# A change to a kernel

A Trainium2 kernel in raw Bass. Each change is traced through the code before it is run; then its result is given, and at the end why.

## The inputs

From the reference program:

~~~python
D_MODEL = 1024
BATCH = 1
SEQ = 256
DEPTH = 2
HEAD_DIM = 64
RET_HEADS = 4
FOX_HEADS = 4
RWKV_HEADS = 4
RET_W = RET_HEADS * HEAD_DIM
FOX_W = FOX_HEADS * HEAD_DIM
RWKV_W = RWKV_HEADS * HEAD_DIM
RET_CHUNK = 128
FOX_BLOCK = 128
ROPE_BASE = 10000.0
DECAY_LORA = 64
AAA_LORA = 64
GATE_LORA = 128
N_BRANCH = 3
D_FF = -(-(8 * D_MODEL) // (3 * 256)) * 256
NORM_EPS = 1e-6
RET_GN_EPS = 1e-5
RWKV_GN_EPS = 64e-5
RET_COLS = 4 * RET_W
FOX_COLS = 3 * FOX_W + FOX_HEADS
RWKV_COLS = 3 * RWKV_W + DECAY_LORA + AAA_LORA + GATE_LORA
GATE_COLS = N_BRANCH * D_MODEL
IN_COLS = RET_COLS + FOX_COLS + RWKV_COLS + GATE_COLS
GRID_W = 64
NQ_A = 4
NKV_A = 2
NQ_B = 4
NKV_B = 2
NH_C = 4
NQ_D = 4
NKV_D = 2
DIFF_DIM = HEAD_DIM // 2
BRANCH_W = 4 * HEAD_DIM
D_MIX = 4 * BRANCH_W
D_IN = (2 * NQ_A + 2 * NKV_A) * HEAD_DIM + (2 * NQ_B + 2 * NKV_B) * HEAD_DIM + 4 * NH_C * HEAD_DIM + (2 * NQ_D + 2 * NKV_D) * 2 * DIFF_DIM
Q_BLOCK = 128
WINDOW = 128
NA_KH = 8
NA_KW = 16
EPS = 1e-6
def setup_inputs(seed=0):
    out = dict(first_inputs(seed))
    for name, value in second_inputs(seed + 1).items():
        if name != "x":
            out[name + "_2"] = value
    return out
def setup_inputs(seed=0):
    import zlib
    import numpy as np
    out = dict(_drawn_inputs(seed))
    spreads = {}
    factors = {'ret_gn': 5.982,
     'fox_q_norm': 8.0,
     'fox_k_norm': 8.0,
     'rwkv_k_k': 8.0,
     'rwkv_k_a': 5.208,
     'rwkv_gn': 5.814,
     'norm_g_2': 6.055,
     'qn_a_2': 8.0,
     'kn_a_2': 8.0,
     'sink_b_2': 8.0,
     'rpb_c_2': 8.0,
     'lam_k1_2': 2.983,
     'lam_q2_2': 6.989,
     'lam_k2_2': 8.0,
     'subln_d_2': 8.0,
     'final_g_2': 2.783}
    for name, (base, spread) in spreads.items():
        noise = np.random.default_rng([zlib.crc32(name.encode()), seed]).standard_normal(out[name].shape)
        drawn = base * np.exp(spread * noise) if base else spread * noise
        out[name] = __import__('jax').numpy.asarray(drawn.astype(out[name].dtype))
    for name, factor in factors.items():
        out[name] = (out[name] * factor).astype(out[name].dtype)
    return out
~~~

## The kernel

This version passes the check below. Parts that the changes do not touch are left out, as marked.

~~~python
from contextlib import ExitStack
import numpy as np
import concourse.bass as bass
from concourse import mybir
F32 = mybir.dt.float32
F32R = mybir.dt.float32r
ALU = mybir.AluOpType
ACT = mybir.ActivationFunctionType
AX = mybir.AxisListType
P = 128
D = 1024
KT = D // P
S = 256
NT = S // P
DEPTH = 2
HD = 64
NH = 4
# ... lines 18 to 112 left out
SPREADS = [*range(2 * DEPTH)]
PAIRED1, PAIRED2 = 10, 12
OUT_PIECES = ((0, 3), (3, 6), (6, 8))
# ... lines 116 to 121 left out
def put(ap, at, n):
    dims = [list(d) for d in ap.ap]
    dims.insert(at, [0, n])
    return bass.AP(tensor=ap.tensor, offset=ap.offset, ap=dims)
class Signal:
    def __init__(self, ctx, nc, name, per, step=1, credit=0):
        self.sem = ctx.enter_context(nc.semaphore(name)) if isinstance(name, str) else name
        self.per, self.step, self.credit = per, step, credit
    def after(self, layer, k):
        return self.sem, layer * (self.per * self.step) + (k + self.credit) * self.step
# ... lines 132 to 134 left out
def build(nc, x_in, w_in, w_fox, lora_w, p_all, w_out, w_gate_up, w_down, cols, vec1, mu, w_in2, w_out2,
          vec2, rpb, tables, out):
    with ExitStack() as ctx:
        def sb(name, shape):
            return ctx.enter_context(nc.sbuf_tensor(name, shape, F32))
        def sig(name, per, step=1, credit=0):
            return Signal(ctx, nc, name, per, step, credit)
        bank = [ctx.enter_context(nc.psum_tensor(f"bank{b}", [P, 512], F32)) for b in range(8)]
# ... lines 143 to 161 left out
        tab, at = {}, 0
# ... lines 163 to 165 left out
        ident = tab["ident"]
        one_col, minus_half, eps6 = (tab["eps"][:, i:i + 1] for i in range(3))
# ... lines 168 to 182 left out
        x_gained = scratch[:, 2048:4096].rearrange("p (k s) -> p k s", k=KT)
        squares = scratch[:, 10752:12800].rearrange("p (k s) -> p k s", k=KT)
        root = sb("root", [P, S])
# ... lines 186 to 200 left out
        wo_high = [nc.alloc_sbuf_tensor_at(f"out_high{q}", [P, 2, D], F32R, offset=o)
                   for q, o in enumerate((scratch_at + 4 * 12288, scratch_at, scratch_at + 4 * 7168, yT_at))]
        wo_low = [nc.alloc_sbuf_tensor_at(f"out_low{q}", [P, 2, D], F32R, offset=ring_at + 8192 * SLOT1[26 + q]) for q in range(4)]
# ... lines 204 to 211 left out
        a_split = [split(f"act_split{b}", scratch_at + 4 * at_, 512) for b, at_ in enumerate((8192, 10752))]
        def passes(a, b):
            return (a[0], b[0]), (a[0], b[1]), (a[1], b[0])
        sumsq = small[:, 2:4]
        rstd_x = small[:, 4:6]
# ... lines 217 to 231 left out
        def goes_on(first, per):
            return Signal(ctx, nc, first.sem, per, first.step, credit=DEPTH * first.per)
        class Norm:
            def __init__(self):
                self.high, self.low, self.sq = (sig(f"norm_{n}", 4) for n in ("high", "low", "squares"))
                self.folded, self.summed, self.sums, self.root, self.diag, self.spread, self.spread_out = \
                    (sig(f"norm_{n}", 1) for n in ("folded", "summed", "sums", "root", "diag", "spread", "spread_out"))
        norms = Norm()
        in_hi = sig("in_high_done", 23)
        in_hi2 = goes_on(in_hi, G2)
        in_lo = sig("in_low_done", 23)
        in_lo2 = goes_on(in_lo, G2)
        x_saved = sig("x_saved", 1, 16)
        x_back = sig("x_back", 1, 16)
        x_saved2, x_back2 = goes_on(x_saved, 1), goes_on(x_back, 1)
# ... lines 247 to 254 left out
        f_gain = sig("f_weights_scaled", 1)
        f_full = sig("f_full", 1)
        f_part = sig("f_part", 1)
        f_parted = sig("f_parted", 1)
# ... lines 259 to 272 left out
        fox_sp = sig("fox_sp", 1)
# ... lines 274 to 277 left out
        fox_aug = sig("fox_aug", 1)
        fox_tp = sig("fox_tp", 4)
        fox_qk = sig("fox_qk", 4)
        class Att:
            def __init__(self, tag, items, branches, first=None):
                self.sc = goes_on(first.sc, items) if first else sig(f"{tag}_scored", items)
                self.mx = goes_on(first.mx, items) if first else sig(f"{tag}_maxed", items)
                self.ex = goes_on(first.ex, items) if first else sig(f"{tag}_exped", items)
                self.tp = goes_on(first.tp, 4 * branches) if first else sig(f"{tag}_ptrans", 4 * branches)
                self.pt = goes_on(first.pt, 4 * branches) if first else sig(f"{tag}_pcopied", 4 * branches)
                self.y = goes_on(first.y, branches) if first else sig(f"{tag}_y", branches)
                self.nm = goes_on(first.nm, 12) if first else sig(f"{tag}_normed", 4)
# ... lines 290 to 362 left out
        b_full = goes_on(g_full, G2)
        b_out = goes_on(g_out, G2)
        b_ss = goes_on(rk_ss, 1)
        b_rs = goes_on(rk_rs, 1)
        b_lam = goes_on(ret_eg, 1)
        b_lame = sig("b_act", 2)
        b_rot = goes_on(rt_msk, 3)
        b_tp = goes_on(rt_p, 8)
        b_qk = goes_on(rt_akc, 8)
        b_gT = goes_on(rt_hc, 3)
        b_dss = goes_on(fox_ss, 1)
        b_drs = goes_on(fox_rstd, 1)
        b_eg = goes_on(rt_yc, 4)
        b_mix = goes_on(rt_pc, 4)
        b_mtp = goes_on(rt_q, 4)
        b_mT = goes_on(rw_cum, 3)
        o2_hi = goes_on(rt_T, 4)
        o2_lo = goes_on(rt_s, 8)
        mx_hi = goes_on(rt_txc, 4)
        mx_lo = goes_on(rt_rqc, 4)
        rpb_in = sig("rpb_in", 1, 16)
# ... lines 384 to 390 stand in the diff
        r_qk = carve(5120, 1024)[0]
        r_st, r_c = carve(0, 1536, 512)
        r_qkT = r_qk.rearrange("p (a i s) -> p a i s", a=2, i=2)
        r_sT = r_st.rearrange("p (h s) -> p h s", h=NH)
        fx, f_sp, f_c = (st[:, 400 + 8 * i:408 + 8 * i].rearrange("p (t h) -> p t h", t=NT) for i in range(3))
        f_n = carve(10752, 1024)[0]
        f_qa, f_ka = (a.rearrange("p (t h c) -> p t h c", t=NT, h=NH) for a in carve(2048, 528, 528))
# ... lines 398 to 434 left out
        def rows_of(half):
            return slice(half * HD, half * HD + HD)
        corners = [(0, 0), (1, 0), (0, 1), (1, 1)]
        def head_cols(t, i, o=0, n=HD):
            c = t * W4 + (2 * i + o) * HD
            return slice(c, c + n)
# ... lines 441 to 444 left out
        bias = carve(6656, 2048)[0].rearrange("p (t h s) -> p t h s", t=NT, h=NH)
# ... lines 446 to 455 left out
        o2_high = [nc.alloc_sbuf_tensor_at(f"out2_high{q}", [P, 2, D], F32R, offset=scratch_at + 4 * (4608 + 2048 * q)) for q in range(2)]
        o2_high += [nc.alloc_sbuf_tensor_at("out2_high2", [P, 2, D], F32R, offset=scratch_at + 4 * 2560), o2_high[0]]
        o2_low = [nc.alloc_sbuf_tensor_at(f"out2_low{q}", [P, 2, D], F32R, offset=ring_at + 8192 * SLOT2[G2 + q]) for q in range(4)]
# ... lines 459 to 469 left out
        def _(sp):
# ... lines 471 to 479 left out
            for l in range(DEPTH):
                ll = slice(l, l + 1)
                for n in range(len(IN_STARTS)):
                    free = [g_full.after(l, n - 3)] if n >= 4 else [ffn_before(l, n)] if l else []
                    if l == 0 and n == 0:
                        half = slice(0, 1024)
                        load([first_half_in], [], 0, ring[:, 0, half], tile(w_in[ll, 0])[:, half])
                        half = slice(1024, 2048)
                        load(ring_in, [], 0, ring[:, 0, half], tile(w_in[ll, 0])[:, half])
                        sp.dma_start(fresh[:, 4:8], x_in[:, 4:8]).then_inc(x_in_b.sem, 16)
                    elif l == 0 and n == 1:
                        half = slice(0, 1024)
                        load([second_half_in], [], 0, ring[:, 1, half], tile(w_in[ll, 1])[:, half])
                        half = slice(1024, 2048)
# ... lines 494 to 498 left out
                    if n == 4:
                        sp.dma_start(vec[:, 0:N_VEC1], vec1[ll].broadcast_to([P, N_VEC1])).then_inc(vec_in.sem, 16)
                        for i, to in enumerate((lora[0:HD, 0, :], lora[HD:P, 0, :], lora[:, 1, :])):
                            sp.dma_start(to, lora_w[ll, i, 0:to.shape[0], :].rearrange("o k n -> (o k) n"))\
                                .then_inc(lora_in.sem, 16)
                        sp.dma_start(w_mu, mu[ll].broadcast_to([P, 1024])).then_inc(mu_in.sem, 16)
                for i, b in enumerate(BRANCHES):
# ... lines 506 to 523 left out
            for l in range(DEPTH):
                ll = slice(l, l + 1)
                for n in range(G2):
# ... lines 527 to 529 left out
                        free = [b_full.after(l, n - 3)]
                    load(ring_in2, free, SLOT2[n], ring[:, SLOT2[n], :], tile(w_in2[ll, n]))
                    if n == 4:
                        sp.wait_ge(*norms.summed.after(2 * DEPTH + l, 1))
                        sp.dma_start(vec[:, 0:N_VEC2], vec2[ll].broadcast_to([P, N_VEC2])).then_inc(vec2_in.sem, 16)
                    if n == 7:
                        sp.dma_start(bias_raw.rearrange("p t h r c -> p (t h r c)"), tile(rpb[ll])).then_inc(rpb_in.sem, 16)
# ... lines 537 to 543 stand in the diff
        @block.tensor
        def _(pe):
            mm, tp = nc.tensor.matmul, nc.tensor.transpose
            def sum_squares(e):
                pe.wait_ge(*norms.folded.after(e, 1))
                for t in range(NT):
                    for c in range(2):
                        sq = squares_mid if e < 2 * DEPTH and e % 2 else squares
                        last = mm(bank[4][:, t * 4:t * 4 + 4], sq[:, c, t * P:(t + 1) * P], tab["ones"][:, 0:4],
                                  start=c == 0, stop=c == 1)
                last.then_inc(norms.summed.sem, 1)
            def spread_roots(e):
                pe.wait_ge(*norms.diag.after(SPREADS.index(e), 1))
                for t in range(NT):
                    last = mm(bank[5][:, t * P:(t + 1) * P], tab["ones"], diag[:, t, :], start=True, stop=True)
                last.then_inc(norms.spread.sem, 1)
            def spread_last():
                pe.wait_ge(*norms.root.after(FINAL, 1))
                for t in range(NT):
                    last = mm(bank[5][:, t * P:(t + 1) * P], rstd_x[:, t:t + 1].broadcast_to([P, P]), ident, start=True, stop=True)
                last.then_inc(norms.spread.sem, 1)
            def split_operands(n, l=None):
                return (in_high[n % 2] if l is None else high2[l][n % 3]), in_low[n % 4]
            def token_major(w, out, t):
                for k in range(KT):
                    h = [v[:, k, t * P:(t + 1) * P] for v in (h_high, x_low)]
                    for i, (a, b) in enumerate(passes(h, [v[:, k, :] for v in w])):
                        last = mm(out, a, b, start=k == 0 and i == 0, stop=k == KT - 1 and i == 2)
                return last
            def half_pair(n, t, e, l=None, blocks=range(4)):
                w = [v[:].rearrange("p k n -> p (k n)").rearrange("p (k n) -> p k n", k=4) for v in split_operands(n, l)]
                for k in blocks:
# ... lines 576 to 579 left out
                    for i, (a, b) in enumerate(passes(h, [v[:, k, :] for v in w])):
# ... lines 581 to 618 left out
            def fill(l, first, end):
                for n in range(first, end):
# ... lines 621 to 624 left out
                    for k in range(4 * k2, 4 * k2 + 4):
                        w = [v[:, k, half * P:(half + 1) * P] for v in split_operands(g)]
                        for i, (a, b) in enumerate(passes(w, (h_high[:, k, :], x_low[:, k, :]))):
# ... lines 628 to 631 left out
            def forget_cols(l):
                pe.wait_ge(*f_gain.after(l, 1))
# ... lines 634 to 637 left out
                last.then_inc(f_part.sem, 1)
            def forget_sums(l):
                pe.wait_ge(*f_parted.after(l, 1))
                for t in range(NT):
                    last = mm(bank[6][:, t * NH:(t + 1) * NH], f_parts[:, t * P:(t + 1) * P], tab["part"], start=True, stop=True)
                last.then_inc(f_full.sem, 1)
            def ret_transposes(l):
# ... lines 645 to 647 left out
                for a in range(2):
                    for i in range(2):
                        for t in range(NT):
                            c = a * W4 + i * P
                            last = tp(bank[(4, 7)[a]][:, i * S + t * P:i * S + (t + 1) * P], r_rot[:, t, c:c + P], ident)
                    last.then_inc(ret_tp.sem, 1)
            def ret_scores(l):
# ... lines 655 to 657 left out
                for i in range(2):
                    qk = [[r_qkT[rows_of(o), a, i, :] for a in range(2)] for o in range(2)]
                    for o, (q, k) in enumerate(qk):
                        mm(bank[4 + 2 * i + o][:, 0:S], k[:, 0:P], q, start=True, stop=True)
                    for o, (q, k) in enumerate(qk):
# ... lines 663 to 674 left out
            def y_transposes(l, b, src, ready, k, done, to):
                pe.wait_ge(*ready.after(l, k))
                for c in range(2):
                    for t in range(NT):
                        last = tp(to[:, c * S + t * P:c * S + (t + 1) * P], src[:, t * W4 + c * P:t * W4 + (c + 1) * P], ident)
                last.then_inc(done.sem, 1)
            def fox_cumsum(l):
                pe.wait_ge(*fox_lf.after(l, 1))
                mm(bank[5][:, 0:NH], tab["tri"], f_sp[:, 0, :], start=True, stop=True)
                mm(bank[5][:, NH:2 * NH], tab["tri"], f_sp[:, 1, :], start=True, stop=False)
                mm(bank[5][:, NH:2 * NH], tab["ones"], f_sp[:, 0, :], start=False, stop=True)\
                    .then_inc(fox_c.sem, 1)
            def fox_transposes(l):
                pe.wait_ge(*fox_aug.after(l, 1))
                pe.sem_inc(passed.sem, 1)
                for a, src in ((0, f_qa), (1, f_ka)):
                    for t in range(NT):
                        for h in range(NH):
                            last = tp(bank[4 + 2 * a + t][0:HD + 2, h * P:(h + 1) * P], src[:, t, h, :], ident)
                        last.then_inc(fox_tp.sem, 1)
            def attention(l, a, i0, b0, items, comps, v, outputs_free=None, causal=False):
# ... lines 696 to 706 left out
                def weigh(h):
# ... lines 708 to 715 left out
                    for kt in range(NT):
                        for t in range(kt if causal else 0, NT):
                            c, i = (kt * NT + t - (kt if causal else 0)) * P, seen(t, causal).start + kt * P
                            last = tp(bank[6][:, c:c + P], w[:, i:i + P], ident)
# ... lines 720 to 744 left out
            def rw_difference(l):
# ... lines 746 to 749 left out
                for t in range(NT):
                    for half in range(2):
                        o, c = bank[4 + 2 * t + half][:], slice(half * 512, half * 512 + 512)
# ... lines 753 to 758 left out
            def rw_lora_transposes(l):
                pe.wait_ge(*rl_s.after(l, 1))
                pe.sem_inc(passed.sem, 1)
                for t in range(NT):
                    s = lo[:, t * W4:(t + 1) * W4]
                    tp(bank[4][:, t * P:(t + 1) * P], s[:, 0:P], ident)
                    last = tp(bank[5][:, t * P:(t + 1) * P], s[:, 2 * HD:W4], ident)
# ... lines 766 to 1160 left out
            def turn(l, base, jobs, ready, nready):
                pe.wait_ge(*ready.after(l, nready))
                for n, pieces in enumerate(jobs):
                    for i, piece in enumerate(pieces):
                        last = tp(bank[4 + n][:, i * P:(i + 1) * P], piece, ident)
                    last.then_inc(b_tp.sem, 1)
            def rows(n, w=HD):
                return slice(n % (P // w) * w, n % (P // w) * w + w)
# ... lines 1169 to 1172 left out
            for l in range(DEPTH):
# ... lines 1174 to 1227 left out
                piece(l, 30, range(4, KT))
                piece(l, 31, range(7))
                y_transposes(l, 3, a_y, b_mix, 4, b_mtp, bank[7])
                piece(l, 31, range(7, KT))
                pe.wait_ge(*mx_hi.after(l, 4))
                piece(l, 32)
# ... lines 1234 to 1242 stand in the diff
        def _(act):
            f = nc.scalar.activation
            def norm(e, source, save=None):
                for j in range(4):
                    act.wait_ge(*x_ready.after(e, j + 1))
                    if e == 0 and j == 0:
                        act.wait_ge(gains_in.sem, 16)
                    for k in (2 * j, 2 * j + 1):
                        last = f(h_high[:, k, :], source[:, k, :], ACT.Copy, scale=gain[:, e, k:k + 1])
                    last.then_inc(norms.high.sem, 1)
                    sq = squares_mid if e < 2 * DEPTH and e % 2 else squares
# ... lines 1254 to 1256 left out
            def sums(e):
                act.wait_ge(*norms.summed.after(e, 1))
                f(sumsq, bank[4][:, 0:8].rearrange("p (t c) -> p t c", t=NT)[:, :, 0], ACT.Copy).then_inc(norms.sums.sem, 1)
            def scaled(to, source, scale):
                for t in range(NT):
                    last = f(to[:, t], source[:, t], ACT.Copy, scale=scale[:, t:t + 1])
                return last
            def in_split2(l, n):
                act.wait_ge(*ring_in2[n % 4].after(l, n // 4 + 1))
                f(high2[l][n % 3][:], ring[:, n % 4, :].rearrange("p (k n) -> p k n", k=KT), ACT.Copy).then_inc(in_hi2.sem, 1)
            def in_split(l, n, slots, done):
                act.wait_ge(*slots[n % 4].after(l, n // 4 + 1))
                f(in_high[n % 2][:], ring[:, n % 4, :].rearrange("p (k n) -> p k n", k=KT), ACT.Copy).then_inc(done.sem, 1)
# ... lines 1270 to 1272 left out
            def out_high(l, q, half=None):
                s = SLOT1[26 + q]
                act.wait_ge(*ring_in[s].after(l, SLOT1[:26 + q].count(s) + 1))
                c = slice(0, 2) if half is None else slice(half, half + 1)
                f(wo_high[q][:, c, :], ring[:, s, :].rearrange("p (k n) -> p k n", k=2)[:, c, :], ACT.Copy).then_inc(wo_hi.sem, 1)
            def merged_high(l, f2):
                act.wait_ge(*mg_out.after(l, 9 + f2))
                f(mT_high[:, 2 * f2:2 * f2 + 2, :], mT[:, 2 * f2:2 * f2 + 2, :], ACT.Copy).then_inc(mt_hi.sem, 1)
            def group(l, g, split=True):
# ... lines 1282 to 1284 left out
                if g == (0 if l else 1):
                    sums(2 * l)
                if g == 1:
                    act.wait_ge(*norms.root.after(2 * l, 1))
                b = bank[g % 4][:].rearrange("p (t c) -> p t c", t=2)
                if g < PAIRED1:
                    if g % 2:
                        to = rw[:, :, (g - 1) * 256:(g + 1) * 256] if g < 4 else rf[:, :, (g - 5) * 256:(g - 3) * 256]
                        for t in range(NT):
                            last = f(to[:, t], bank[(g - 1 + t) % 4][:], ACT.Copy, scale=rstd_x[:, t:t + 1])
                            if g < 4:
                                c = slice((g - 1) * 256, (g + 1) * 256)
                                last = f(rw_high[:, t, c], bank[(g - 1 + t) % 4][:], ACT.Copy, scale=rstd_x[:, t:t + 1])
                        last.then_inc(g_out.sem, 2)
                elif g < 11:
                    scaled(rf[:, :, (g - 4) * 256:(g - 3) * 256], b, rstd_x).then_inc(g_out.sem, 1)
                else:
                    m = 2 * GATE_ORDER[g - 11]
                    f(gate[:, m:m + 2, :], b, ACT.Copy).then_inc(g_out.sem, 1)
                if 11 <= g < 21 and split:
                    in_split(l, g + 2, ring_in, in_hi)
            def gate_tanh(l, i):
                act.wait_ge(*gt_n.after(l, 2 * i + 2))
                g_ = gate[:, 16 - 8 * i:24 - 8 * i, :]
                f(g_, g_, ACT.Tanh, scale=0.5).then_inc(gt.sem, 1)
            def y_copy(l, b, tp_s, to, from_bank, done, scale=1.0):
                act.wait_ge(*tp_s.after(l, b + 1))
                f(to, from_bank[:].rearrange("p (c s) -> p c s", c=2), ACT.Copy, scale=scale).then_inc(done.sem, 1)
            def attention(l, a, i0, b0, comps, source, causal=False, sink=False):
                def exps(n):
# ... lines 1315 to 1320 left out
                    for t in range(NT):
                        i = (i0 + n) * 2 + t
                        c = seen(t, causal)
                        last = f(a_p[:, n % 2, c], source(n)[:, c], ACT.Exp,
                                 bias=nmax[:, i:i + 1], accum_out=psum_[:, i:i + 1])
                    if sink:
                        last = f(st[:, 204 + 2 * n:206 + 2 * n], nmax[:, (i0 + n) * 2:(i0 + n) * 2 + 2], ACT.Exp, bias=v2("sink")[:, n:n + 1])
                    last.then_inc(a.ex.sem, 1)
                def copy(h):
                    act.wait_ge(*a.tp.after(l, b0 + h + 1))
                    w = seen(1, causal).stop
                    f(a_pt[:, h % 2, 0:w], bank[6][:, 0:w], ACT.Copy).then_inc(a.pt.sem, 1)
# ... lines 1333 to 1336 left out
            f(small[:, 10:11], zeros[:, 0:1].bitcast(F32), ACT.Copy)
            act.wait_ge(gains_in.sem, 16)
            def first_high(j):
                act.wait_ge((x_in_s, x_in_b)[j // 2].sem, 16)
                for k in (2 * j, 2 * j + 1):
                    last = f(h_high[:, k, :], fresh[:, k, :], ACT.Copy, scale=gain[:, 0, k:k + 1])
# ... lines 1343 to 1347 left out
            f(in_high[0][:, 0:4, :], first[:, 0:4, :], ACT.Copy).then_inc(first_hi.sem, 1)
            act.wait_ge(*ring_in[0].after(0, 1))
            f(in_high[0][:, 4:8, :], first[:, 4:8, :], ACT.Copy).then_inc(in_hi.sem, 1)
# ... lines 1351 to 1354 left out
            f(in_high[1][:, 0:4, :], second[:, 0:4, :], ACT.Copy).then_inc(first_hi.sem, 1)
            act.wait_ge(*ring_in[1].after(0, 1))
            f(in_high[1][:, 4:8, :], second[:, 4:8, :], ACT.Copy).then_inc(in_hi.sem, 1)
            for j in range(4):
                f(squares[:, 2 * j:2 * j + 2, :], fresh[:, 2 * j:2 * j + 2, :], ACT.Square).then_inc(norms.sq.sem, 1)
            act.dma_start(x_kept, fresh).then_inc(x_saved.sem, 16)
            for l in range(DEPTH):
                group(l, 0)
                group(l, 1)
                act.wait_ge(*f_part.after(l, 1))
                f(f_parts, bank[6][:, 0:S], ACT.Copy).then_inc(f_parted.sem, 1)
                group(l, 2)
                act.wait_ge(*f_full.after(l, 1))
                scaled(fx, bank[6][:, 0:2 * NH].rearrange("p (t h) -> p t h", t=NT), rstd_x).then_inc(f_out.sem, 1)
# ... lines 1369 to 1372 left out
                f(rows4(lo)[:, :, HD:2 * HD], rw[:, :, 3 * W4 + HD:3 * W4 + 2 * HD], ACT.Copy)
                f(rows4(lo)[:, :, 2 * HD:W4], rw[:, :, 3 * W4 + 2 * HD:4 * W4], ACT.Tanh, scale=0.5).then_inc(rl_e.sem, 1)
# ... lines 1375 to 1377 left out
                for i in range(2):
                    last = f(w_lT[:, i, :], bank[4 + i][:, 0:S], ACT.Copy)
# ... lines 1380 to 1382 left out
                f(w_lw_a, w_lw_a, ACT.Tanh, scale=0.5).then_inc(rl_ez.sem, 1)
                act.wait_ge(*rl_mm.after(l, 3))
                f(w_g, bank[4][:], ACT.Copy).then_inc(rl_g.sem, 1)
# ... lines 1386 to 1389 left out
                f(w_em, bank[5][:], ACT.Exp, scale=-1.0)
                f(w_ex, w_t1, ACT.Exp).then_inc(rw_ex.sem, 1)
                act.wait_ge(*rw_fs.after(l, 1))
                f(w_f3[:, 0:16], bank[6][:, 0:16], ACT.Copy).then_inc(rw_fc.sem, 1)
# ... lines 1394 to 1396 left out
                for a in range(2):
                    act.wait_ge(*ret_tp.after(l, a + 1))
                    f(r_qkT[:, a], bank[(4, 7)[a]][:].rearrange("p (i s) -> p i s", i=2), ACT.Copy, scale=0.125 if a else 1.0)\
# ... lines 1400 to 1403 left out
                f(r_eg.rearrange("p (t c) -> p t c", t=NT), rf[:, :, 3 * W4:4 * W4], ACT.Tanh, scale=0.5).then_inc(ret_eg.sem, 1)
                act.drain()
                f(f_sp, f_sp, ACT.Ln, bias=one_col).then_inc(fox_sp.sem, 1)
                group(l, 10)
                group(l, 11)
                for a in range(2):
                    for t in range(NT):
                        act.wait_ge(*fox_tp.after(l, 2 * a + t + 1))
                        f(f_qk[0:HD + 2, a, :, t * P:(t + 1) * P],
                          bank[4 + 2 * a + t][0:HD + 2, :].rearrange("p (h s) -> p h s", h=NH), ACT.Copy)\
# ... lines 1414 to 1426 left out
                f(yT[:, 1], bank[7][:].rearrange("p (c s) -> p c s", c=2), ACT.Copy, scale=0.5).then_inc(y_T.sem, 1)
                y_copy(l, 0, y_tp, yT[:, 0], bank[6], y_T, 0.25)
                for t in range(NT):
                    for i, to in enumerate((m_art, m_bk)):
                        act.wait_ge(*rt_tp.after(l, 2 * t + i + 1))
                        f(to[t], bank[4 + 2 * t + i][:].rearrange("p (a b s) -> p a b s", a=2, b=2), ACT.Copy).then_inc(rt_T.sem, 1)
                def matrices_copied(t):
                    act.wait_ge(*rt_mat.after(l, 2 * t + 2))
                    for o in range(2):
                        last = f(m_at[:, t, o], bank[6 + o][:, 0:S].rearrange("p (a i c) -> p a i c", a=2, i=2), ACT.Copy)
# ... lines 1437 to 1459 left out
                for t in range(NT):
                    for c in range(2):
                        last = f(m_h[t][:, c], bank[4 + c][:, t * P:(t + 1) * P].rearrange("p (i v) -> p i v", i=2), ACT.Copy)
                last.then_inc(rt_hc.sem, 1)
                def output_copied(t):
                    act.wait_ge(*rt_y.after(l, t + 1))
                    for c in range(2):
                        last = f(w_y[rows_of(c), t * W4:(t + 1) * W4], bank[4 + c][rows_of(c), t * S:(t + 1) * S], ACT.Copy)
# ... lines 1468 to 1483 left out
                def high(part, it, half, use, used=None, pair=None):
# ... lines 1485 to 1487 left out
                    f(w_split[part if pair is None else pair][:, 0, :], ring[:, 3 * half + part, :], ACT.Copy).then_inc(w_hi[part].sem, 1)
# ... lines 1489 to 1491 left out
                def ff_beside_copy(it, half, part):
                    act.wait_ge(*ff_gu.after(l, it * 2 + 1 + part))
                    for f_ in range(2):
                        last = f((ff_e, ff_t)[part][:, half, f_ * S:f_ * S + S], bank[2 * part + f_][:, 0:S], ACT.Copy)
# ... lines 1496 to 1509 left out
                sums(2 * l + 1)
# ... lines 1511 to 1530 left out
            def pair_out(l, g):
                act.wait_ge(*b_full.after(l, g + 2))
                for t in range(NT):
                    last = f(z2[:, t, g * 256:(g + 2) * 256], bank[(g + t) % 4][:], ACT.Copy, scale=rstd_x[:, t:t + 1])
# ... lines 1535 to 1538 left out
            def turned(l, n, width, scale):
                for i, (to, cols, s_) in enumerate(((q_T, 512, scale), (k_T, width, 1.0))):
                    act.wait_ge(*b_tp.after(l, n + i + 1))
                    f(to[:, 0:cols // S, :], bank[4 + i][:, 0:cols].rearrange("p (h s) -> p h s", s=S), ACT.Copy, scale=s_)\
                        .then_inc(b_qk.sem, 1)
            def gate_sigmoid(l, c0):
                e = b_eg_t.rearrange("p (t c) -> p t c", t=NT)
                f(e, z2[:, :, c0:c0 + W4], ACT.Tanh, scale=0.5).then_inc(b_eg.sem, 1)
            qs = HD ** -0.5
            for l in range(DEPTH):
                f(small[:, 9:10], eps6, ACT.Sqrt)
# ... lines 1550 to 1552 left out
                sums(2 * DEPTH + l)
                act.wait_ge(*norms.root.after(2 * DEPTH + l, 1))
                pair_out(l, 0)
                act.wait_ge(*b_ss.after(l, 1))
                f(st[:, 112:124], st[:, 100:112], ACT.Sqrt, scale=1.0 / HD, bias=eps6).then_inc(b_rs.sem, 1)
# ... lines 1558 to 1566 left out
                def out_high(q):
                    s = SLOT2[G2 + q]
                    act.wait_ge(*ring_in2[s].after(l, SLOT2[:G2 + q].count(s) + 1))
                    f(o2_high[q][:], ring[:, s, :].rearrange("p (k n) -> p k n", k=2), ACT.Copy).then_inc(o2_hi.sem, 1)
                def mixed_high(n):
                    act.wait_ge(*b_mT.after(l, n + 1))
                    f(mix_high[n][:], mixT[n], ACT.Copy).then_inc(mx_hi.sem, 1)
# ... lines 1574 to 1629 left out
                scaled(z2[:, :, (G2 - 1) * 256:G2 * 256], bank[(G2 - 1) % 4][:].rearrange("p (t c) -> p t c", t=2), rstd_x)\
# ... lines 1631 to 1649 left out
                f(small[:, 9:10], eps6, ACT.Sqrt)
# ... lines 1651 to 1654 left out
                f(st[:, 236:244], st[:, 228:236], ACT.Sqrt, scale=1.0 / HD, bias=eps6).then_inc(b_drs.sem, 1)
                if l + 1 < DEPTH:
                    in_split2(l + 1, 0)
                y_copy(l, 3, b_mtp, mix_high[3][:], bank[7], mx_hi, 0.5)
                if l + 1 < DEPTH:
                    act.wait_ge(*wo2.after(l, 3))
                    in_split2(l + 1, 1)
                if l + 1 < DEPTH:
                    norm(2 * DEPTH + l + 1, fresh, x_saved2)
                else:
# ... lines 1665 to 1674 stand in the diff
            stt, rec = nc.vector.scalar_tensor_tensor, nc.vector.reciprocal
            fence = dve.drain
            def norm(e, add, source, low):
                def low_part(j):
                    dve.wait_ge(*norms.high.after(e, j + 1))
                    for k in (2 * j, 2 * j + 1):
                        last = stt(low[:, k, :], source[:, k, :], gain[:, e, k:k + 1], h_high[:, k, :].bitcast(F32),
# ... lines 1682 to 1689 left out
            def fold(e):
                sq = squares_mid if e < 2 * DEPTH and e % 2 else squares
# ... lines 1692 to 1697 left out
            def diagonal(e):
                dve.wait_ge(*norms.root.after(e, 1))
                for t in range(NT):
                    last = ts(diag[:, t, :], ident, rstd_x[:, t:t + 1], None, ALU.mult)
                last.then_inc(norms.diag.sem, 1)
            def spread(e):
                dve.wait_ge(*norms.spread.after(SPREADS.index(e), 1))
                cp(root[:], bank[5][:, 0:S]).then_inc(norms.spread_out.sem, 1)
# ... lines 1706 to 1710 left out
            def half_split2(l, n, half):
                dve.wait_ge(*in_hi2.after(l, n + 1))
                k = slice(4 * half, 4 * half + 4)
# ... lines 1714 to 1717 left out
            def half_split(l, n, half):
                dve.wait_ge(*in_hi.after(l, n + 1))
                k = slice(4 * half, 4 * half + 4)
# ... lines 1721 to 1728 left out
            def rope(dst, t1, t2, src, heads, name, half):
                c, s = (tab[f"rope_{name}_{k}"].rearrange("p (t c) -> p t c", t=NT) for k in "cs")
                tt(t1, src, put(c, 2, heads), ALU.mult)
                for e in range(2):
                    a, b = slice(e * half, (e + 1) * half), slice((1 - e) * half, (2 - e) * half)
                    if 2 * half == HD:
                        tt(t2[:, :, :, a], src[:, :, :, b], put(s[:, :, a], 2, heads), ALU.mult)
                        continue
                    for t in range(NT):
                        o, i, w = (v.rearrange("p h (b c) -> p h b c", c=2 * half) for v in (t2[:, t], src[:, t], put(s[:, t], 1, heads)))
# ... lines 1739 to 1745 left out
            def centre(dst, src, n, mean):
# ... lines 1747 to 1750 left out
                tt(dst, src, put(mean, 2, HD), ALU.subtract)
# ... lines 1752 to 1817 left out
            def normalise(sums):
                rec(sums, sums)
                fence()
                r = put(sums.rearrange("p (h t) -> p t h", t=NT), 3, HD)
# ... lines 1822 to 1846 left out
            for l in range(DEPTH):
                fold(2 * l)
                dve.wait_ge(*wf_in.after(l, 1))
                tt(w_f32[:, :, 0:NH], w_f[:], put(gain[:, 2 * l, :], 2, NH), ALU.mult).then_inc(f_gain.sem, 1)
# ... lines 1851 to 1855 left out
                spread(2 * l)
                def projected_low(i):
                    dve.wait_ge(*g_out.after(l, 2 * i + 2))
                    c = slice(512 * i, 512 * i + 512)
# ... lines 1860 to 1863 left out
                if l == 0:
                    dve.wait_ge(shift_in.sem, 16)
                    for i, n in enumerate(("dshift", "carry")):
                        last = cp(shift[:, i], tab[n])
# ... lines 1868 to 1873 left out
                tt(fx, fx, put(v1("f_bias"), 1, NT), ALU.add)
# ... lines 1875 to 1909 left out
                for i, (to, n) in enumerate(((w_lw, "w0"), (w_a, "a0"))):
                    dve.wait_ge(*rl_mm.after(l, i + 1))
                    tt(rows4(to), rows4(bank[6 + i][:]), put(v1(n), 1, NT), ALU.add).then_inc(rl_z.sem, 1)
# ... lines 1913 to 1954 left out
                dve.wait_ge(*fox_sp.after(l, 1))
# ... lines 1956 to 1969 left out
                ts(f_ka[:, :, :, HD:HD + 1], c_sum, -1.0, None, ALU.mult).then_inc(fox_aug.sem, 1)
# ... lines 1971 to 2075 left out
                def third_gates():
                    dve.wait_ge(*g_out.after(l, 23))
                    for half in range(2):
                        g_ = gate[:, 4 * half:4 * half + 4, :]
                        tt(g_, g_, put(root[:], 1, 4), ALU.mult).then_inc(gt_n.sem, 1)
# ... lines 2081 to 2129 left out
                def ff_add(it, part, to):
                    dve.wait_ge(*ff_beside[part].after(l, it + 1))
                    for f in range(2):
                        c = slice(f * S, f * S + S)
                        last = tt(to[:, c], bank[2 * part + f][:, S:2 * S], to[:, c], ALU.add)
                    last.then_inc(ff_added[part].sem, 1)
                def ff_gate(it, half, added=False):
# ... lines 2137 to 2140 left out
                    tt(e, e, put(root[:], 1, 2), ALU.mult).then_inc(ff_gr.sem, 1)
                def ff_silu(it, half, added=False):
# ... lines 2143 to 2147 left out
                    tt(t2, t2, put(root[:], 1, 2), ALU.mult)
# ... lines 2149 to 2168 left out
                spread(2 * l + 1)
# ... lines 2170 to 2195 left out
                def fed(j):
                    dve.wait_ge(*ff_end.after(l, j + 1))
                    k = slice(2 * j, 2 * j + 2)
# ... lines 2199 to 2201 left out
            for l in range(DEPTH):
# ... lines 2203 to 2221 left out
                def out_low(q, k):
                    dve.wait_ge(*o2_hi.after(l, q + 1))
                    tt(o2_low[q][:, k], ring[:, SLOT2[G2 + q], k * D:(k + 1) * D], o2_high[q][:, k].bitcast(F32), ALU.subtract)\
# ... lines 2225 to 2236 left out
                q0, k0 = VEC2["lam_q1"][0], VEC2["lam_k1"][0]
                tt(st[:, 260:324], vec[:, q0:q0 + 64], vec[:, k0:k0 + 64], ALU.mult)
# ... lines 2239 to 2244 left out
                tt(q_rot, qk6(0), put(st[:, 112:124].rearrange("p (t h) -> p t h", t=NT), 3, HD), ALU.mult)
                fence()
                for h0, h1, n in ((0, 4, "qn_a"), (4, 6, "kn_a")):
                    tt(q_rot[:, :, h0:h1, :], q_rot[:, :, h0:h1, :], put(put(v2(n), 1, h1 - h0), 1, NT), ALU.mult)
# ... lines 2249 to 2263 left out
                window = tab["window"].rearrange("p (t s) -> p t s", t=NT)
# ... lines 2265 to 2271 left out
                attention(l, att, 8, 4, 1, lambda n: bias[:, :, n, :],
# ... lines 2273 to 2287 left out
                tt(g8, g8, put(st[:, 330:394], 1, 8), ALU.mult)
# ... lines 2289 to 2295 left out
                tt(y8, o8, put(st[:, 236:244], 2, HD), ALU.mult)
# ... lines 2297 to 2303 left out
                def mixed2(j):
                    dve.wait_ge(*wo2_end.after(l, j + 1))
                    k = slice(2 * j, 2 * j + 2)
                    tt(fresh[:, k, :], x[:, k, :], bank[j][:].rearrange("p (f s) -> p f s", f=2), ALU.add)\
                        .then_inc(x_ready.sem, 1)
                if l + 1 < DEPTH:
                    norm(2 * DEPTH + l + 1, mixed2, fresh, x_low)
            for j in range(4):
                mixed2(j)
                fence()
                for k in (2 * j, 2 * j + 1):
                    ts(x_gained[:, k, :], fresh[:, k, :], gain[:, FINAL, k:k + 1], None, ALU.mult)
# ... lines 2316 to 2322 stand in the diff
            def inverse_root(out_, sums, scale, bias, done):
                n = sums.shape[1]
                pool.sem_inc(passed.sem, 1)
                if scale is not None:
                    nc.gpsimd.tensor_scalar(sums, sums, scale, bias, ALU.mult, ALU.add)
                    pool.drain()
                nc.gpsimd.tensor_tensor(out_, sums, minus_half.broadcast_to([P, n]), ALU.pow).then_inc(done.sem, 1)
            def norm(e):
                pool.wait_ge(*norms.sums.after(e, 1))
                inverse_root(rstd_x, sumsq, 1.0 / D, 1e-6, norms.root)
# ... lines 2333 to 2338 left out
            for l in range(DEPTH):
# ... lines 2340 to 2347 left out
                def out_low(q, half, hi):
                    pool.wait_ge(*wo_hi.after(l, hi))
                    for c in (slice(0, D // 2), slice(D // 2, D)):
                        nc.gpsimd.tensor_tensor(wo_low[q][:, half, c], ring[:, SLOT1[26 + q], half * D + c.start:half * D + c.stop],
                                                wo_high[q][:, half, c].bitcast(F32), ALU.subtract).then_inc(wo_lo_p.sem, 1)
                def gate_scale(i):
                    pool.wait_ge(*g_out.after(l, 15 + 4 * i))
                    for half in range(2):
                        g_ = gate[:, 16 - 8 * i + 4 * half:20 - 8 * i + 4 * half, :]
                        nc.gpsimd.tensor_tensor(g_, g_, put(root[:], 1, 4), ALU.mult).then_inc(gt_n.sem, 1)
# ... lines 2358 to 2369 left out
            near = tab["near"].rearrange("p (t r c) -> p t r c", t=NT, r=4)
            for l in range(DEPTH):
                pool.wait_ge(late_in.sem, 16)
                pool.wait_ge(*rpb_in.after(l, 1))
                pool.wait_ge(*b_mix.after(l, 2))
                for t in range(NT):
                    nc.gpsimd.tensor_tensor(bias[:, t].rearrange("p h (r c) -> p h r c", r=4), bias_raw[:, t],
# ... lines 2377 to 2382 stand in the diff
    a = {n: np.asarray(v) for n, v in inputs.items()}
    def flat(names, widths):
        return np.concatenate([a[n].reshape(DEPTH, w) for n, w in zip(names, widths)], axis=1)
    lora_w = np.zeros((DEPTH, 3, P, W4), np.float32)
    for i, n in enumerate(("rwkv_w2", "rwkv_a2", "rwkv_g2")):
        lora_w[:, i, :a[n].shape[1]] = a[n]
# ... lines 2389 to 2395 left out
    def by_rows(w):
        return w.reshape(DEPTH, -1, 2, P, D).transpose(0, 1, 3, 2, 4).reshape(DEPTH, -1, P, 2048)
# ... lines 2398 to 2410 left out
    mix2 = np.arange(D)
# ... lines 2412 to 2440 left out
    return np.ascontiguousarray(r.results[0]["out_dram"].reshape(P, KT, S).transpose(2, 1, 0)).reshape(1, S, D)
~~~

## The check

Each version is built for the chip and then run in the instruction-level simulator with its race detector on. The run must end, and the outputs must be finite and agree with the reference within bounds. A version can fail by a data race, a semaphore race, a deadlock, NaN or inf, wrong values, a read of memory that it has not written, or a refusal by the build. The simulator fills memory that was never written with NaN and refuses most reads of bytes that still belong to an earlier tile. The race detector takes semaphore waits and drains, with what follows from them, as order. Queue order serves between TensorE's matmuls and transposes, except in the row-tile case below; on another engine it does not order a compute instruction's write after an earlier compute instruction's read, whatever the distance. It also counts as data races, when nothing orders them, two engines on one PSUM bank and 32-partition quadrant, reads included; two matmuls from different row tiles of one tiling mode into one bank and quadrant; and two Pool instructions in which different Q7 cores both read or both write the same 16 partitions, the cores being counted from each operand's start partition. A wait on an engine's compute instruction covers its earlier compute instructions. Most reads of SBUF or PSUM bytes last written under another tensor's name are refused, padding included.

## Change 1, to the kernel above

~~~diff
--- before.py
+++ after.py
@@ -384,7 +384,8 @@
         bias_ok = goes_on(rl_z, 2)
         wo2 = sig("wo2_full", 3)
         wo2_end = goes_on(ff_end, 4)
-        fin = sig("fin", 3)
+        fin = sig("fin", 2)
+        last_part, last_parted, last_root, fin_pool = (goes_on(s, 1) for s in (f_part, f_parted, f_gain, fox_sp))
         passed = sig("passed", 0)
         out_done = sig("out_done", 0, 16)
         r_t1, r_rot, r_t2 = (a.rearrange("p (t c) -> p t c", t=NT) for a in carve(10752, 1024, 1024, 1024))
@@ -537,7 +538,7 @@
                 for q, n in enumerate((10, 11, 12, 12)):
                     s = SLOT2[G2 + q]
                     load(ring_in2, [b_full.after(l, n)], s, ring[:, s, :], tile(w_out2[ll, q]))
-            for i, (k0, k1) in enumerate(OUT_PIECES):
+            for i, (k0, k1) in enumerate(OUT_PIECES[:2]):
                 sp.wait_ge(*fin.after(0, i + 1))
                 sp.dma_start(out[:, k0:k1], squares[:, k0:k1]).then_inc(out_done.sem, 16)
             sp.wait_ge(out_done.sem, 48)
@@ -1234,9 +1235,13 @@
                 piece(l, 33)
             for j in range(4):
                 pe.wait_ge(*norms.sq.after(FINAL, j + 1))
-                for t in range(NT):
-                    for c in (2 * j, 2 * j + 1):
-                        last = mm(bank[4 + t][:, 0:4], squares[:, c, t * P:(t + 1) * P], tab["ones"][:, 0:4], start=c == 0, stop=c == KT - 1)
+                for c in (2 * j, 2 * j + 1):
+                    q = slice(32 * (c % 4), 32 * (c % 4) + 32)
+                    last = mm(bank[4][q, 0:S], tab["ones"][:, 0:32], squares[:, c, :], start=c < 4, stop=c >= 4)
+            last.then_inc(last_part.sem, 1)
+            pe.wait_ge(*last_parted.after(0, 1))
+            for t in range(NT):
+                last = mm(bank[6][:, 4 * t:4 * t + 4], root[:, t * P:(t + 1) * P], tab["ones"][:, 0:4], start=True, stop=True)
             last.then_inc(norms.summed.sem, 1)
             spread_last()
         @block.scalar
@@ -1665,10 +1670,16 @@
                     for j in range(4):
                         act.wait_ge(*x_ready.after(FINAL, j + 1))
                         f(squares[:, 2 * j:2 * j + 2, :], fresh[:, 2 * j:2 * j + 2, :], ACT.Square).then_inc(norms.sq.sem, 1)
+                    act.wait_ge(*last_part.after(0, 1))
+                    f(root[:], bank[4][:, 0:S], ACT.Copy).then_inc(last_parted.sem, 1)
                     act.wait_ge(*norms.summed.after(FINAL, 1))
-                    for t in range(NT):
-                        last = f(sumsq[:, t:t + 1], bank[4 + t][:, 0:1], ACT.Sqrt, scale=1.0 / D, bias=eps6)
-                    last.then_inc(norms.sums.sem, 1)
+                    f(sumsq, bank[6][:, 0:8].rearrange("p (t c) -> p t c", t=NT)[:, :, 0], ACT.Sqrt, scale=1.0 / (32 * D), bias=eps6)\
+                        .then_inc(norms.sums.sem, 1)
+                    act.wait_ge(*norms.spread.after(len(SPREADS), 1))
+                    f(root[:], bank[5][:, 0:S], ACT.Copy).then_inc(last_root.sem, 1)
+                    act.wait_ge(*fin_pool.after(0, 1))
+                    k0, k1 = OUT_PIECES[2]
+                    act.dma_start(out[:, k0:k1], squares[:, k0:k1]).then_inc(out_done.sem, 16)
         @block.vector
         def _(dve):
             tt, ts, cp, red = nc.vector.tensor_tensor, nc.vector.tensor_scalar, nc.vector.tensor_copy, nc.vector.tensor_reduce
@@ -2316,7 +2327,7 @@
             dve.wait_ge(*norms.sums.after(FINAL, 1))
             rec(rstd_x, sumsq).then_inc(norms.root.sem, 1)
             dve.wait_ge(*norms.spread.after(len(SPREADS), 1))
-            for k0, k1 in OUT_PIECES:
+            for k0, k1 in OUT_PIECES[:2]:
                 tt(squares[:, k0:k1, :], x_gained[:, k0:k1, :], put(bank[5][:, 0:S], 1, k1 - k0), ALU.mult).then_inc(fin.sem, 1)
         @block.gpsimd
         def _(pool):
@@ -2377,6 +2388,9 @@
                                             put(near[:, t], 1, NH), ALU.add).then_inc(bias_ok.sem, 1)
                 if l + 1 < DEPTH:
                     norm(2 * DEPTH + l + 1)
+            pool.wait_ge(*last_root.after(0, 1))
+            k0, k1 = OUT_PIECES[2]
+            nc.gpsimd.tensor_tensor(squares[:, k0:k1, :], x_gained[:, k0:k1, :], put(root[:], 1, k1 - k0), ALU.mult).then_inc(fin_pool.sem, 1)
 def kernel(**inputs):
     import concourse.bacc as bacc
     from concourse.bass_utils import run_bass_kernel_spmd
~~~

### Trace

1. The diff, hunk by hunk.
- `fin` per 3 becomes 2; four continuations `last_part, last_parted, last_root, fin_pool` are placed on the semaphores of `f_part, f_parted, f_gain, fox_sp`.
- SP stores `OUT_PIECES[:2]`, k 0:3 and 3:6; `out_done` is still awaited at 48.
- PE: the final sums go to bank 4 in four 32-partition strips, then `root` against ones into bank 6, columns 0:8.
- ACT: copies bank 4 to `root`, takes the square root from bank 6 with scale 1/(32·D), copies bank 5 to `root`, and issues the third store.
- DVE: multiplies two pieces by bank 5 instead of three.
- Pool: multiplies k 6:8 by `root`.

2. Semaphore values. `goes_on(s, 1)` gives credit DEPTH * first.per = 2 for a per-1 signal, so `after(0, 1)` is (1 + 2) * 1 = 3. `f_part` gets one increment per layer from `forget_cols` (2), then `last.then_inc(last_part.sem, 1)` makes 3. `f_parted` gets 2 from ACT's `f_parts` copy and a third from the `root` copy. `f_gain` gets 2 from DVE's `w_f32` product, and the bank 5 copy makes 3. `fox_sp` gets 2 from `Ln`, and Pool's product makes 3. Could an early increment satisfy a late wait? Each third increment sits downstream of the layer loops that made the first two, and each wait needs all three. Whether some left-out continuation shares one of these semaphores does not show; the printed lines count correctly.

3. `out_done`: SP issues two stores (32) and ACT one (16), which is 48. `fin` is incremented twice and awaited at 1 and 2. Both sums agree.

4. PE strips. For j = 0, c = 0 and 1 write `bank[4][0:32, 0:256]` and `[32:64]` with `start=True`; for j = 1, c = 2 and 3 write 64:96 and 96:128, also starting; for j = 2, c = 4 and 5 return to strips 0 and 1 with `start=False, stop=True`; for j = 3, c = 6 and 7 close strips 2 and 3. Does one start clear another group's bits? The Trainium skill's PSUM page says the zero region is the bank times the quadrants written, so four groups in four quadrants are independent. Stationary is [128, 32] and moving is [128, 256], all 128 rows, so these are column tiles of one row tile, with starts 0, 32, 64 and 96, which the TensorE page allows. Output is 256 fp32 columns, half a bank. This one closes.

5. Arithmetic. Each of the 32 rows of strip q holds the sum over partitions of squares for c = q and c = q + 4. `root` then has 128 rows; summing them with ones in `mm(bank[6][:, 4*t:4*t+4], root[:, t*P:(t+1)*P], ones)` gives 32 times the sum over all 8 c. `scale=1.0 / (32 * D)` removes the 32. The read `bank[6][:, 0:8]` viewed as (t c) at c = 0 takes columns 0 and 4, the two token tiles, into `sumsq` of two columns. The values are correct.

6. `root` as a buffer. It is [P, S] fp32, and ACT writes it from bank 4 after `last_part`. PE reads it after `last_parted`. ACT's second write comes after `norms.spread` value 5, which PE increments after the bank 6 matmuls in its queue, so the read is finished. Pool reads after `last_root`. Every read follows a write of `root` by the same name.

7. Chain for a hang: squares, PE strips, ACT copy, PE bank 6, ACT sqrt, DVE `rec` increments `norms.root`, PE `spread_last`, ACT bank 5 copy, Pool product, ACT store. Each wait points backwards; there is no cycle.

8. Pool's product. Operands are `squares`, `x_gained` and `root`, all SBUF fp32 starting at partition 0, so Pool touches no PSUM. `x_gained[:, 6:8]` was written by DVE's `ts` before `rec`; the wait on `rec` through PE and ACT covers it. Overwriting `squares[:, 6:8]` follows PE's reads of it, since `last_root` lies after `norms.spread`. DVE's writes are k 0:6 and Pool's 6:8, so they are disjoint. ACT's DMA waits `fin_pool`. Ordered.

9. Bank 5 readers. Who reads it after `spread_last`? DVE: `dve.wait_ge(*norms.spread.after(len(SPREADS), 1))`, then for (0, 3) and (3, 6) `tt(squares..., x_gained..., put(bank[5][:, 0:S], 1, k1 - k0), ALU.mult)`. ACT: `act.wait_ge(*norms.spread.after(len(SPREADS), 1))`, then `f(root[:], bank[5][:, 0:S], ACT.Copy)`. `SPREADS` has 4 entries, so both wait for the same value, 4 + 1 = 5.

10. Is there any order between these two? ACT's copy increments `last_root`, on which only Pool waits; DVE has no printed wait on it, and after its spread wait the next lines are the two products. DVE's products increment `fin`, on which only SP waits; ACT's copy has no wait on `fin`. The previous ACT instruction is the `Sqrt`, and the DVE side's `rec` preceded the spread, which orders only the earlier work. So from value 5 on, DVE reads all 128 partitions of bank 5 for 3·256 elements twice, while ACT reads the same bank and all four quadrants for 256 elements.

11. Do two reads matter? The check names two engines on one PSUM bank and quadrant, reads included. The Trainium skill's PSUM page also says ScalarE-read with VectorE-read on one bank and quadrant raises the collision on every execute, same bytes or not. Before the change only DVE read bank 5 here. The copy added on ACT is therefore an unordered access in the same bank.

12. Remaining places. Banks 4 and 6: PE's writes to bank 6 follow ACT's `last_parted`, which is late in ACT's queue. DVE's last reads of bank 6, if any, are in left-out lines. Bank 4 was already used here by the earlier code.

13. Weighing. Counts, arithmetic, buffers and the wait chain all hold. The one fault is ACT and DVE released together by `norms.spread` value 5 onto bank 5. It needs no rare schedule, since nothing orders the two on any schedule. The forecast is a data race, in the form of a PSUM bank conflict between ACT's copy to `root` and DVE's final products.

Verdict before the run: it fails with a data race (chance of passing: 4 in 100).

### Result

The version failed with a data race.

~~~text
PsumBankConflict: PSUM bank conflict (core 0): Activation READ(bank5) and the earlier DVE READ(bank5) both use PSUM bank 5, partitions 0-31, and nothing orders them: the earlier instruction is DVE instruction #1182 and engine Activation is only synchronized with DVE instructions through #1180.
Prior Instruction I-10406 : DVE TensorTensor out=[dt.float32@scratch_set+11520:[[14336, 128], [1, 768]]] in=[dt.float32@scratch_set+2816:[[14336, 128], [1, 768]], dt.float32@bank5_set:[[512, 128], [0, 3], [1, 256]]] op=AluOpType.mult  update:S[fin]++1
Current Instruction I-8486 : ACT Activation wait:S[norm_spread]>=5 out=[dt.float32@root_set:[[256, 128], [1, 256]]] in=[dt.float32@bank5_set:[[512, 128], [1, 256]], 0, 1, 0] func=ActivationFunctionType.Copy  update:S[f_weights_scaled]++1
~~~

## Trying a fix

Steps 9 to 11 found this. The prior read is DVE #1182, the product for k 3:6; the current one is ACT's copy to `root`, released at `norm_spread` 5 and knowing DVE only through #1180. One engine alone must read bank 5; `root` already carries its values.

~~~diff
--- before.py
+++ after.py
@@ -2327,7 +2327,7 @@
             dve.wait_ge(*norms.sums.after(FINAL, 1))
             rec(rstd_x, sumsq).then_inc(norms.root.sem, 1)
-            dve.wait_ge(*norms.spread.after(len(SPREADS), 1))
+            dve.wait_ge(*last_root.after(0, 1))
             for k0, k1 in OUT_PIECES[:2]:
-                tt(squares[:, k0:k1, :], x_gained[:, k0:k1, :], put(bank[5][:, 0:S], 1, k1 - k0), ALU.mult).then_inc(fin.sem, 1)
+                tt(squares[:, k0:k1, :], x_gained[:, k0:k1, :], put(root[:], 1, k1 - k0), ALU.mult).then_inc(fin.sem, 1)
         @block.gpsimd
         def _(pool):
~~~

DVE now waits for `last_root` at 3 and reads `root`, so only ACT reads bank 5 at the end. ACT's wait on the spread still carries DVE past PE's reads of `squares`. Pool and DVE only read `root` and write disjoint pieces; no count changes and no cycle appears. The remaining risk is a hidden fault in left-out lines, such as an earlier user of banks 4 or 6, or of `root`. Chance of passing: 84 in 100.

The patched version passed the check.

The run confirms that no conflict is left once DVE reads `root` and waits for `last_root`; the patched version was not run on a chip. The patch cures the fault. It gives up DVE's start beside ACT's copy, while nothing orders DVE's products and Pool's against each other. "One engine alone must read bank 5" is too strong: ordered readers are allowed, so ACT's copy could instead wait for `fin` at 2, which would hold Pool back.

## Why change 1 failed

The rule comes from the message and the stated check: two engines on one PSUM bank and 32-partition quadrant need an order, reads included. The Trainium skill's PSUM page agrees. Before the change ACT's last read of bank 5 was the `Sqrt` at t = 1, which `norms.sums`, `norms.root` and `norms.spread` put ahead of DVE's products.

A chip can be harmed where the two reads overlap in time: that page measured, with overlapping streams, ScalarE-read with VectorE-read on one bank and quadrant raising `PSUM_COLLISION` on 20 of 20 executes, with colliding readers mostly getting wrong data. This kernel on a chip is not run.

The trace in hindsight. The forecast before the first run was right, and steps 9 to 11 decided it.

Step 11's "Before the change only DVE read bank 5 here" holds only for the time after `spread_last`: the removed `Sqrt` on ACT read `bank[4 + t][:, 0:1]`, which is bank 5 at t = 1, before it.

Step 2 left the sharing of semaphores by left-out continuations open, and step 12 left DVE's last reads of bank 6 open. The patched version keeps the semaphores of step 2 and the bank 6 matmuls, so in the simulator neither doubt was a fault.

To carry over. When a change gives a second engine an access to a PSUM bank and 32-partition quadrant that another engine also uses, check that something orders the two accesses, because two reads of one bank and quadrant also conflict.
